# A change to a kernel

A Trainium2 kernel in raw Bass. Each change is traced through the code before it is run; then its result is given, and at the end why.

## The inputs

From the reference program:

~~~python
D_MODEL = 1024
BATCH = 1
SEQ = 256
DEPTH = 2
N_MIXERS = 2
N_A = (DEPTH + 1) // 2
N_B = DEPTH // 2
EPS = 1e-6
A_HEADS = 4
A_DQK = D_MODEL // 8
A_DV = D_MODEL // 4
A_CHUNK = 64
A_TOK = 2 * A_HEADS * A_DQK + 2 * A_HEADS * A_DV + 2 * A_HEADS
B_HEADS = 16
B_KV_HEADS = 2
B_GROUP = B_HEADS // B_KV_HEADS
B_HD = D_MODEL // 16
B_WINDOW = 128
B_BLOCK = 128
B_TOK = (B_HEADS + 2 * B_KV_HEADS) * B_HD
ROT_DIM = B_HD // 4
ROPE_THETA = 500000.0
N_MEM = 256
M_HEADS = 4
M_HD = D_MODEL // 8
M_Q = M_HEADS * M_HD
A_IN = A_TOK + M_Q
B_IN = B_TOK + M_Q
A_OUT = A_HEADS * A_DV + M_Q
B_OUT = B_HEADS * B_HD + M_Q
D_FF = 256 * ((8 * D_MODEL // 3 + 255) // 256)
HEAD_DIM = 64
BLOCK_Q = 128
NORM_EPS = 1e-6
MLA_HEADS = 8
MLA_Q_RANK = 256
MLA_KV_RANK = 128
MLA_NOPE = 64
MLA_ROPE = 32
MLA_V = 64
ROPE_BASE = 10000.0
DIFF_HEADS = 4
DIFF_QK = 64
DIFF_V = 2 * DIFF_QK
DIL_CONFIGS = ((128, 1), (512, 4), (2048, 16))
DIL_GROUPS = len(DIL_CONFIGS)
DIL_HEADS_PER_GROUP = 4
def setup_inputs(seed=0):
    out = dict(first_inputs(seed))
    for name, value in second_inputs(seed + 1).items():
        if name != "x":
            out[name + "_2"] = value
    return out
def setup_inputs(seed=0):
    import zlib
    import numpy as np
    out = dict(_drawn_inputs(seed))
    spreads = {}
    factors = {'mem_norm_g': 7.283,
     'xa_q_norm_g': 8.0,
     'xa_k_norm_g': 8.0,
     'a_h_norm_g': 2.908,
     'b_q_norm_g': 8.0,
     'b_k_norm_g': 8.0,
     'b_sinks': 38.272,
     'ev_cq_g_2': 5.752,
     'ev_ckv_g_2': 3.177,
     'ev_lam_k2_2': 34.456,
     'ffn_conv_b_2': 5.046,
     'ev_lam_q1_2': 8.0,
     'ev_lam_k1_2': 8.0,
     'ev_subln_g_2': 8.0,
     'ev_post_g_2': 3.341,
     'od_pre_g_2': 3.13,
     'od_post_g_2': 3.967,
     'ffn_post_g_2': 2.774}
    for name, (base, spread) in spreads.items():
        noise = np.random.default_rng([zlib.crc32(name.encode()), seed]).standard_normal(out[name].shape)
        drawn = base * np.exp(spread * noise) if base else spread * noise
        out[name] = __import__('jax').numpy.asarray(drawn.astype(out[name].dtype))
    for name, factor in factors.items():
        out[name] = (out[name] * factor).astype(out[name].dtype)
    return out
~~~

## The kernel

This version passes the check below. Parts that the changes do not touch are left out, as marked.

~~~python
from contextlib import ExitStack
import numpy as np
import concourse.bass as bass
from concourse import mybir
F32 = mybir.dt.float32
F32R = mybir.dt.float32r
I32 = mybir.dt.int32
ALU = mybir.AluOpType
ACT = mybir.ActivationFunctionType
AX = mybir.AxisListType.X
P = 128
D = 1024
# ... lines 13 to 17 left out
BANK = 512
# ... lines 19 to 31 left out
LATE_SCALED = ("ffn1_0", "mix_a", "ffn2_0", "ffn1_1", "mix_b", "ffn2_1", "mix_e", "mix_o", "conv_0", "conv_1")
SIZES = [P * s for _, sizes in STAGE_UNITS for s in sizes]
OFFSETS = np.concatenate([[0], np.cumsum(SIZES)]).astype(int) * P
FIRST_UNIT = {}
# ... lines 36 to 42 left out
def split_below(split, c, cnt, upto):
    while cnt.split < min(upto, c.units):
        split(c, cnt.split, None)
        cnt.split += 1
def split_hi(c, u, turn):
    step = 0 if turn is None else turn[0] * turn[1]
# ... lines 49 to 55 left out
def split_lo(c, u, turn):
    step = 0 if turn is None else turn[0] * turn[1]
# ... lines 58 to 60 left out
        last = c.dve.tensor_tensor(c.wlo[:, slot, s], c.wraw[:, raw, s], c.whi[:, slot, s].bitcast(F32), ALU.subtract)
# ... lines 62 to 93 left out
    step = 0 if turn is None else turn[0] * turn[1]
# ... lines 95 to 100 left out
def load_stage(c, name, sizes):
    u, end = FIRST_UNIT[name], FIRST_UNIT[name] + len(sizes)
# ... lines 103 to 122 left out
        last = pe.matmul(out, a, b, start=start and i == 0, stop=stop and i == 2, skip_group_check=skip)
# ... lines 124 to 126 left out
    pe.matmul(bank, w_hi, x_both, start=k == 0, stop=False)
# ... lines 128 to 131 left out
def first_products_pe(c, cnt, banks, u, ready, late, groups=None, operands=None):
# ... lines 133 to 144 left out
        for g, (first, n) in enumerate(groups or ()):
# ... lines 146 to 150 left out
def feature_sums_pe(c, sq, first, counted=None):
# ... lines 152 to 159 left out
        last = c.pe.matmul(c.ps_sum[:, P:T], c.mean_d[:, :], v[:, P:T], start=False, stop=True).then_inc(c.sum_done, 1)
# ... lines 161 to 201 left out
    for g, (first, n) in enumerate(groups):
# ... lines 203 to 218 left out
def post_norm_dve(c, cnt, kind, gain, half=False):
# ... lines 220 to 225 left out
        first, n = groups[g]
        return v[:, first:first + n, :]
    def scaled(g):
        both = c.inv[:, :].unsqueeze(1).to_broadcast([P, groups[g][1], T])
# ... lines 230 to 234 left out
        first, n = groups[g]
# ... lines 236 to 267 left out
    act_step(c, cnt, c.act.activation(dst, src, ACT.Ln, bias=c.eps[:, 0:1]))
# ... lines 269 to 306 left out
    pe, u0, g0 = c.pe, FIRST_UNIT[name], cnt.out
# ... lines 308 to 311 left out
        step = 0 if turn is None else turn * 4
# ... lines 313 to 342 left out
        bank = c.ps_gemm[:, (g0 + n) % 4, :]
# ... lines 344 to 353 left out
    cnt.out = g0 + KD
# ... lines 355 to 362 left out
def ffn_act(c, cnt, name, conv, after, ahead):
    act, u0, g0 = c.act, FIRST_UNIT[name], cnt.out
# ... lines 365 to 378 left out
    def rounded(j, turn, step):
        act.wait_ge(c.hid_ready, NF * cnt.ffn + j + 1 + step)
        act.activation(c.h_flat[:, hidden_slice(turn, j, 0)], c.hid[:, j % 2, :], ACT.Copy).then_inc(c.hid_hi_ready, 1)
    def hidden(j, turn):
        step = 0 if turn is None else turn * 4
# ... lines 384 to 386 left out
        if conv is None:
            act.wait_ge(c.unit_done, u0 + j + 1 + step)
# ... lines 389 to 392 left out
        if conv is None:
            b = (g0 + 2 * j) % 4
            act.activation(c.cv[:, j % 2, :, :], c.ps_gemm[:, b:b + 2, T:2 * T], ACT.Copy).then_inc(c.rest_ready, 1)
# ... lines 396 to 417 left out
    u0, g0 = u0 + NF, g0 + (NF if conv is not None else 2 * NF)
    for n in range(KD):
# ... lines 420 to 428 left out
        act.activation(c.sq[:, n % 2, :], after[:, n * T:(n + 1) * T], ACT.Square).then_inc(c.sq_ready, 1)
# ... lines 430 to 432 left out
    cnt.out = g0 + KD
    cnt.sq += KD
    cnt.split = min(u0 + 2 * KD + 1, c.units)
# ... lines 436 to 439 left out
def ffn_dve(c, cnt, name, conv, src, gain, ahead, post):
    dve, u0, g0 = c.dve, FIRST_UNIT[name], cnt.out
# ... lines 442 to 448 left out
    def rest(j, turn):
        step = 0 if turn is None else turn * 4
        dve.wait_ge(c.hid_hi_ready, NF * cnt.ffn + j + 1 + step)
        hi, lo = c.h_flat[:, hidden_slice(turn, j, 0)], c.h_flat[:, hidden_slice(turn, j, 1)]
        dve.tensor_tensor(lo, c.hid[:, j % 2, :], hi.bitcast(F32), ALU.subtract).then_inc(c.hid_lo_ready, 1)
# ... lines 454 to 456 left out
    def convolved(j, turn):
        step = 0 if turn is None else turn * 4
        m = NF * cnt.conv + j
        bank = c.ps_gemm[:, (g0 + j) % 4, :].rearrange("p (s t) -> p s t", t=T)
        dve.wait_ge(c.unit_done, u0 + j + 1 + step)
# ... lines 462 to 478 left out
    def summed(j, turn):
        step = 0 if turn is None else turn * 4
# ... lines 481 to 486 left out
        dve.tensor_tensor(v, c.ps_gemm[:, b:b + 2, 0:T], v, ALU.add).then_inc(c.bank_free, 2)
# ... lines 488 to 507 left out
    u0, g0 = u0 + NF, g0 + (NF if conv is not None else 2 * NF)
    for n in range(KD):
# ... lines 510 to 513 left out
        dve.wait_ge(c.unit_done, u0 + 2 * n + 2)
        bank = c.ps_gemm[:, (g0 + n) % 4, :]
# ... lines 516 to 538 left out
    cnt.out = g0 + KD
    cnt.sq += KD
    cnt.split = min(u0 + 2 * KD + 1, c.units)
# ... lines 542 to 567 left out
def dve_step(c, cnt, ins):
    cnt.step += 1
    ins.then_inc(c.dve_steps, 1)
    c.dve.wait_ge(c.dve_steps, cnt.step)
# ... lines 572 to 576 left out
def bank_of(c, g):
    return c.ps_gemm[:, g % 4, :]
def feature_tiles_pe(c, cnt, u, tiles, ks, x_hi, x_lo, ready=None, done=True, late=False, groups=None):
# ... lines 580 to 592 left out
    if done:
        last.then_inc(c.unit_done, 1)
def token_unit_pe(c, u, banks, width, ks, per, part, x_hi, x_lo, first_block=0, tts=(0, 1)):
    c.pe.wait_ge(c.lo_ready, u + 1)
    for tt in tts:
# ... lines 598 to 603 left out
    if tts[-1]:
        last.then_inc(c.unit_done, 1)
def token_tiles_pe(c, cnt, u, units, width, ks, x_hi, x_lo, first_block=0):
# ... lines 607 to 609 left out
def split_for(split, c, cnt, u):
    split_below(split, c, cnt, u + 1 + SPLIT)
def take(c, cnt, u, dst, src_cols, scale=None, tt=None):
    split_for(split_lo, c, cnt, u)
    c.dve.wait_ge(c.unit_done, u + 1)
# ... lines 615 to 617 left out
    else:
        both = c.inv[:, :].unsqueeze(1).to_broadcast([P, 2, T])
# ... lines 620 to 626 left out
def copy_out(c, cnt, u, dst):
    split_for(split_lo, c, cnt, u)
    c.dve.wait_ge(c.unit_done, u + 1)
    c.dve.tensor_copy(dst, bank_of(c, cnt.out)).then_inc(c.bank_free, 1)
# ... lines 631 to 633 left out
    for tt in range(2):
        last = c.pe.transpose(c.ps_t[:, tt:tt + 1], c.inv[0:1, tt * P:(tt + 1) * P], c.ident[0:1, 0:1])
    last.then_inc(c.inv_turned, 1)
    cnt.columns += 1
def inverse_columns_dve(c, cnt):
    cnt.columns += 1
    c.dve.wait_ge(c.inv_turned, cnt.columns)
    c.dve.tensor_copy(c.inv_col[:, :], c.ps_t[:, 0:2]).then_inc(c.inv_columns, 1)
    c.dve.wait_ge(c.inv_columns, cnt.columns)
def head_squares_act(c, cnt, src, ready, value):
    c.act.wait_ge(ready, value)
    if cnt.hn:
        c.act.wait_ge(c.hn_sum, cnt.hn)
    c.act.activation(c.hsq[:, 0:src.shape[-1]], src, ACT.Square).then_inc(c.hn_sq, 1)
    cnt.hn += 1
def head_inverse_act(c, cnt, width):
    c.act.wait_ge(c.hn_sum, cnt.hi + 1)
    if cnt.hi:
        c.act.wait_ge(c.hn_used, cnt.hi)
    inverse_root_act(c, cnt, c.hinv[:, 0:width], c.ps_sum[:, 0:width]).then_inc(c.hn_inv, 1)
    cnt.hi += 1
def head_sum_pe(c, cnt, mean, width, parts=1):
    c.pe.wait_ge(c.hn_sq, cnt.hn + 1)
    if cnt.hn:
        c.pe.wait_ge(c.hn_inv, cnt.hn)
    c.pe.wait_ge(c.inv_ready, cnt.norm)
    for i in range(parts):
        last = c.pe.matmul(c.ps_sum[:, 0:width], mean[:, :], c.hsq[:, i * width:(i + 1) * width],
                           start=i == 0, stop=i == parts - 1)
    last.then_inc(c.hn_sum, 1)
    cnt.hn += 1
def head_inverse_dve(c, cnt):
    cnt.hn += 1
    c.dve.wait_ge(c.hn_inv, cnt.hn)
# ... lines 668 to 680 left out
def scores_pe(c, job, n, bank):
    if job.needs is not None:
        c.pe.wait_ge(*job.needs)
    for first, ident, bias, fresh in job.bias:
        cols = bias.shape[1] if len(bias.shape) == 2 else bias.shape[1] * bias.shape[2]
        out = bank[:, first:first + cols]
        if len(bias.shape) == 3:
            out = out.rearrange("p (h w) -> p h w", w=bias.shape[2])
        c.pe.matmul(out, ident, bias, start=fresh, stop=False, skip_group_check=True)
    for first, width, pairs in job.scores:
        for a, (q, k) in enumerate(pairs):
            last = c.pe.matmul(bank[:, first:first + width], q, k, start=a == 0 and not job.bias, stop=a == len(pairs) - 1,
                               skip_group_check=bool(job.bias))
    if job.swapped:
        last.then_inc(c.rows_done, 1)
        c.pe.wait_ge(c.rows_done, job.swapped[0])
        for first, width, q, k in job.swapped[1]:
            last = c.pe.matmul(bank[:, first:first + width], q, k, start=False, stop=True, skip_group_check=True)
    last.then_inc(c.scores_ready, 1)
def turn_bank(c, cnt, two):
    return c.ps_gemm[:, two, :] if two and cnt.turn % 2 else c.ps_t
def turn_pe(c, cnt, job, n, g, two=0):
    c.pe.wait_ge(c.probs_ready, n + 1)
    c.pe.wait_ge(c.turned_taken, cnt.turn - 1 if two else cnt.turn)
    bank = turn_bank(c, cnt, two)
    for b in range(4 * g, min(4 * g + 4, job.blocks)):
        last = c.pe.transpose(bank[:, b % 4 * P:(b % 4 + 1) * P], prob_block(c, job, n % 3, b), c.ident[:, :])
    last.then_inc(c.turned, 1)
    cnt.turn += 1
def values_pe(c, cnt, job, bank, taken=None, turned=None):
    c.pe.wait_ge(c.turned_taken, cnt.turn if taken is None else taken)
    turned = c.pt if turned is None else turned
    for view, terms in job.values:
# ... lines 714 to 721 stand in the diff
    c.act.wait_ge(c.max_ready, n + 1)
    if n >= 3:
        c.act.wait_ge(c.values_done, n - 2)
    s, w = n % 3, job.width
    if job.sink is not None:
        c.act.activation(c.small[:, s, 48:48 + job.heads], c.small[:, s, 48:48 + job.heads], ACT.Exp)
    for h in range(job.heads):
        last = c.act.activation(c.ss[:, s, h * w:(h + 1) * w], bank[:, h * job.stride:h * job.stride + w], ACT.Exp,
                                scale=job.scale if job.rows is None else job.rows[0][h],
                                bias=c.small[:, s, 16 + h:17 + h], accum_out=c.small[:, s, 32 + h:33 + h])
    last.then_inc(c.exp_ready, 1)
def turned_act(c, cnt, job, n, g, two=0, dst=None):
    if n and g == 0 and dst is None:
        c.act.wait_ge(c.values_done, n)
    w = min(4, job.blocks - 4 * g) * P
    c.act.wait_ge(c.turned, cnt.turn + 1)
    c.act.activation((c.pt if dst is None else dst)[:, 4 * g * P:4 * g * P + w], turn_bank(c, cnt, two)[:, 0:w], ACT.Copy).then_inc(c.turned_taken, 1)
    cnt.turn += 1
def outputs_act(c, cnt, job, n, bank):
    if job.raw is not None:
        return
    rows, y0, tiles, tok = job.y
    c.act.wait_ge(c.values_done, n + 1)
    src = bank[rows, 0:tiles * P].rearrange("p (n t) -> p n t", t=P)
    c.act.activation(c.y_hi[rows, y0:y0 + tiles, tok:tok + P], src, ACT.Copy).then_inc(c.y_hi_ready, 1)
    cnt.yh += 1
def maxima_dve(c, cnt, job, n, bank):
    dve, s, h = c.dve, n % 3, job.heads
    dve.wait_ge(c.scores_ready, n + 1)
    m, nm, sd = (c.small[:, s, a:a + h] for a in (0, 16, 48))
    heads = bank[:, 0:h * job.stride].rearrange("p (h w) -> p h w", w=job.stride)[:, :, 0:job.width]
    dve_step(c, cnt, dve.tensor_reduce(m, heads, AX, ALU.max))
    if job.rows is not None:
        m, nm, sd = (v.rearrange("p (r i) -> p r i", r=2) for v in (m, nm, sd))
        dve_step(c, cnt, dve.tensor_tensor(nm, m, job.rows[1], ALU.mult))
        dve_step(c, cnt, dve.tensor_tensor(nm, nm, job.rows[2], ALU.min))
        dve.tensor_tensor(sd, job.sink, nm, ALU.add).then_inc(c.max_ready, 1)
    else:
        dve.tensor_scalar(nm, m, -job.scale, None, ALU.mult).then_inc(c.max_ready, 1)
def rounded_act_copy(c, twin, v):
    c.act.activation(twin, v, ACT.Copy).then_inc(c.rounded, 1)
# ... lines 763 to 765 left out
def divide_dve(c, cnt, job, n):
    dve, s, h, w = c.dve, n % 3, job.heads, job.width
    dve.wait_ge(c.exp_ready, n + 1)
    den, sd = (c.small[:, s, a:a + h] for a in (32, 48))
    v3 = c.ss[:, s, 0:job.cols].rearrange("p (h w) -> p h w", w=w)
    if job.sink is not None:
        dve_step(c, cnt, dve.tensor_tensor(den, den, sd, ALU.add))
# ... lines 773 to 777 left out
    if job.differ:
        dve_step(c, cnt, ins)
        first, second = c.ss[:, s, 0:job.kept], c.ss[:, s, job.kept:job.cols]
        ins = dve.tensor_tensor(first, first, second, ALU.add)
    ins.then_inc(c.probs_ready, 1)
def outputs_dve(c, cnt, job, n, bank):
    if job.raw is None:
        rows, y0, tiles, tok = job.y
        c.dve.wait_ge(c.y_hi_ready, cnt.yh + 1)
        src = bank[rows, 0:tiles * P].rearrange("p (n t) -> p n t", t=P)
        c.dve.tensor_tensor(c.y_lo[rows, y0:y0 + tiles, tok:tok + P], src,
                            c.y_hi[rows, y0:y0 + tiles, tok:tok + P].bitcast(F32),
                            ALU.subtract).then_inc(c.values_taken, 1)
        cnt.yh += 1
    else:
# ... lines 793 to 817 stand in the diff
        if after is not None and i < end - 3:
            after(i)
    n = cnt.job + end - 2
    for g in range(jobs[end - 2].groups):
        turn_pe(c, cnt, jobs[end - 2], n, g, 1)
    taken = cnt.turn
    if after is not None:
# ... lines 825 to 845 stand in the diff
        outputs_act(c, cnt, job, n, c.ps_gemm[:, 0, :])
        if after is not None:
            after(i)
    n = cnt.job + end - 1
    for g in range(jobs[end - 1].groups):
        turned_act(c, cnt, jobs[end - 1], n, g, 1, last_turned(c, n))
# ... lines 852 to 876 stand in the diff
            divide_dve(c, cnt, jobs[i + 2], n + 2)
        outputs_dve(c, cnt, job, n, c.ps_gemm[:, 0, :])
        if after is not None:
            after(i)
# ... lines 881 to 887 stand in the diff
def memory_jobs(c):
    jobs = []
    for tt in range(2):
        t = slice(tt * P, (tt + 1) * P)
# ... lines 892 to 896 left out
def pair(v, i):
    return v[:, 2 * i:2 * i + 2, :].rearrange("p h t -> p (h t)")
# ... lines 899 to 901 left out
def normed_queries_dve(c, cnt, i):
    head_inverse_dve(c, cnt)
    v = pair(c.mq, i)
    c.dve.scalar_tensor_tensor(v, v, c.qk_gain[:, 0:1], c.hinv[:, 0:2 * T], ALU.mult, ALU.mult).then_inc(c.hn_used, 1)
def normed_keys_dve(c, cnt, i):
    head_inverse_dve(c, cnt)
    v = pair(c.mem_k, i)
    c.dve.tensor_tensor(v, v, c.hinv[:, 0:2 * T], ALU.mult).then_inc(c.hn_used, 1)
def project_pe(c, cnt, u0, ks, y_ready, first=0):
# ... lines 911 to 914 left out
def project_act(c, cnt, u0, ks, src, ahead=False):
# ... lines 916 to 919 left out
    for n in range(0, KD, wide):
# ... lines 921 to 923 left out
        bank = bank_of(c, cnt.out)
        cnt.out += 1
        for k in range(n, n + wide):
            if src is c.x:
                c.act.wait_ge(c.bank_free, cnt.out)
            else:
                c.act.wait_ge(c.unit_done, u + 1)
# ... lines 931 to 943 left out
def project_dve(c, cnt, u0, ks, post=None, ahead=None):
    per = OUT_TILES[ks]
    wide = min(per, 2)
    for n in range(0, KD, wide):
        u = u0 + n // per
        last = u0 + (KD - 1) // per
# ... lines 950 to 957 left out
        c.dve.wait_ge(c.unit_done, u + 1)
        bank = bank_of(c, cnt.out)[:, 0:wide * T]
# ... lines 960 to 974 left out
        c.dve.tensor_tensor(c.x2[:, s], c.x2[:, s], bank, ALU.add).then_inc(c.bank_free, 1)
# ... lines 976 to 990 left out
def memory_pe(c, cnt):
    bank = next_bank(c, cnt)
# ... lines 993 to 999 left out
    last.then_inc(c.unit_done, 1)
# ... lines 1001 to 1009 left out
def early_hi_act(c, cnt, dst, src, gain, first=None):
# ... lines 1011 to 1019 left out
def early_lo_dve(c, cnt, dst, src, hi, gain, first=None):
    for k in range(KD):
# ... lines 1022 to 1025 left out
        c.dve.scalar_tensor_tensor(dst[:, k, :], src[:, k, :], c.gains[:, gain + k:gain + k + 1],
                                   hi[:, k, :].bitcast(F32), ALU.mult, ALU.subtract).then_inc(c.xlo_ready, 1)
# ... lines 1028 to 1045 left out
def memory_dve(c, cnt, gain, x_gain):
    c.dve.memset(c.eps[:, :], EPS).then_inc(c.filled, 1)
# ... lines 1048 to 1062 left out
    c.dve.wait_ge(c.unit_done, 4)
    for mt in range(2):
        c.dve.tensor_scalar(c.mem_v[:, mt, :], bank_of(c, cnt.out), c.inv_col[:, mt:mt + 1], None, ALU.mult).then_inc(c.bank_free, 1)
# ... lines 1066 to 1076 left out
def mix_a_pe(c, cnt, a):
    pe, u0 = c.pe, FIRST_UNIT["mix_a"]
# ... lines 1079 to 1092 left out
    jobs, n, banks = memory_jobs(c), cnt.job, []
# ... lines 1094 to 1097 left out
    def weighted_values(side):
        for tt, h in OUTPUTS[side]:
            if side and h == 2 and tt:
                pe.wait_ge(c.turned_taken, cnt.turn)
            if side and h == 3 and tt:
                pe.wait_ge(c.values_taken, cnt.job)
# ... lines 1104 to 1116 left out
    pe.wait_ge(c.hn_used, cnt.hn)
# ... lines 1118 to 1120 left out
    pe.wait_ge(c.exp_ready, n + 1)
# ... lines 1122 to 1124 left out
    pe.wait_ge(c.inv_columns, cnt.columns)
    for tt in range(2):
# ... lines 1127 to 1130 left out
    pe.wait_ge(c.exp_ready, n + 2)
    for h in range(A_HEADS):
        last = pe.matmul(c.ps_s[:, h * T:(h + 1) * T], c.one_row[0:4, h, :], a.neg_m[0:4, :], start=True, stop=True)
# ... lines 1134 to 1149 left out
        last = pe.matmul(c.ps_s[:, h * P:(h + 1) * P], a.k[:, h, P:T], a.q[:, h, P:T], start=True, stop=True)
# ... lines 1151 to 1159 left out
    pe.wait_ge(c.values_taken, n + 1)
# ... lines 1161 to 1171 left out
    for t in range(2):
        parts.append(next_bank(c, cnt))
        pe.wait_ge(c.lo_ready, u0 + 14 + t + 1)
        pe.wait_ge(c.values_taken, cnt.job)
# ... lines 1176 to 1183 left out
    for t in range(2):
        out_part(t, parts[t], range(4, 8)).then_inc(c.unit_done, 1)
    project_pe(c, cnt, u0 + 14, 12, (c.a_y_split, 4), 2)
def mix_a_act(c, cnt, a):
    act, u0 = c.act, FIRST_UNIT["mix_a"]
    inverse_act(c, cnt)
    act.dma_start(a.norm_gain, c.dram["a_norm"].to_broadcast([P, D])).then_inc(c.a_gain_in, 16)
    g0 = cnt.out
# ... lines 1192 to 1203 left out
    jobs, n, ring = memory_jobs(c), cnt.job, cnt.out + 6
# ... lines 1205 to 1207 left out
    def output_gates(chunk):
        act.wait_ge(c.inv_columns, cnt.columns)
        for tt in range(2):
            act.wait_ge(c.unit_done, u0 + 10 + 2 * chunk)
# ... lines 1212 to 1236 left out
        for i, (tt, h) in enumerate(OUTPUTS[side], 4 * side):
# ... lines 1238 to 1247 left out
        for tt in range(2):
# ... lines 1249 to 1263 left out
    dve, u0 = c.dve, FIRST_UNIT["mix_a"]
# ... lines 1265 to 1277 left out
    bank = bank_of(c, cnt.out)
# ... lines 1279 to 1295 left out
    jobs, n = memory_jobs(c), cnt.job
    def values(chunk):
        for tt in range(2):
# ... lines 1299 to 1301 left out
        for tt in range(2):
# ... lines 1303 to 1317 left out
    for tt in range(2):
# ... lines 1319 to 1324 left out
        last = dve.tensor_scalar(a.w0[:, h, :], c.ps_s[:, h * T:(h + 1) * T], a.g_col[:, h:h + 1], 0.0, ALU.add, ALU.min)
    for h in range(A_HEADS):
        last = dve.tensor_scalar(a.w1[:, h, :], c.ps_s[:, h * T + P:(h + 1) * T], a.g_col[:, 4 + h:5 + h], 0.0,
                                 ALU.add, ALU.min)
# ... lines 1329 to 1347 left out
        for tt in range(2):
# ... lines 1349 to 1353 left out
        for i, (tt, h) in enumerate(OUTPUTS[side], 4 * side):
# ... lines 1355 to 1367 left out
        for tt, h in OUTPUTS[side]:
# ... lines 1369 to 1410 left out
    b.eps = room.take(1)
# ... lines 1412 to 1422 left out
    jobs = []
# ... lines 1424 to 1448 left out
        chunk, tt = divmod(step - 1, 2)
        c.pe.wait_ge(c.b_heads_ready, chunk + 2)
        tiles_ = [(tt, 4 * chunk + i) for i in range(4)]
    for j, (tt, i) in enumerate(tiles_):
        src = b.qk[:, tt, 2 * i:2 * i + 2, :].rearrange("p h d -> p (h d)")
        last = c.pe.transpose(bank[:, j * P:(j + 1) * P], src, c.ident[:, :])
    last.then_inc(c.b_turned, 1)
def turned_heads_act(c, b, step, bank):
# ... lines 1457 to 1462 left out
    chunk, tt = divmod(step - 1, 2)
    c.act.activation(b.q[:, 4 * chunk:4 * chunk + 4, tt * P:(tt + 1) * P], bank.rearrange("p (n t) -> p n t", t=P),
                     ACT.Copy).then_inc(c.b_turned_taken, 1)
def mix_b_pe(c, cnt, b):
    pe, u0, g0 = c.pe, FIRST_UNIT["mix_b"], cnt.out
# ... lines 1468 to 1471 left out
    jobs, windows, n, banks = memory_jobs(c), window_jobs(c, b), cnt.job, []
# ... lines 1473 to 1485 left out
    pe.wait_ge(c.hn_used, cnt.hn)
    pe.wait_ge(c.exp_ready, n)
    scores_pe(c, jobs[0], n, c.ps_s)
    unit(2)
    pe.wait_ge(c.exp_ready, n + 1)
    scores_pe(c, jobs[1], n + 1, c.ps_s)
    unit(3)
    pe.wait_ge(c.inv_columns, cnt.columns)
# ... lines 1494 to 1503 left out
    pe.wait_ge(c.exp_ready, n + 2)
# ... lines 1505 to 1508 left out
    pe.wait_ge(c.values_taken, n + 1)
# ... lines 1510 to 1512 left out
    pe.wait_ge(c.values_taken, n + 2)
    turn_heads_pe(c, b, 3, c.ps_sum)
    cnt.job += 2
    def after(i):
        if i == 0:
            pe.wait_ge(c.b_turned_taken, 4)
            turn_heads_pe(c, b, 4, c.ps_sum)
# ... lines 1520 to 1522 left out
def mix_b_act(c, cnt, b):
    act, u0 = c.act, FIRST_UNIT["mix_b"]
# ... lines 1525 to 1529 left out
    g0 = cnt.out
    jobs, windows, n = memory_jobs(c), window_jobs(c, b), cnt.job
    cnt.columns += 1
    def first_queries():
        act.wait_ge(c.inv_columns, cnt.columns)
        act.wait_ge(c.unit_done, u0 + 5)
        act.wait_ge(c.bank_free, g0 + 4)
        for tt in range(2):
# ... lines 1538 to 1540 left out
        first, heads = ((16, 2), (0, 8), (8, 8))[step]
# ... lines 1542 to 1594 left out
    def between(i):
        turned_heads_act(c, b, 3, c.ps_sum)
        roots(2)
    def after(i):
        if i == 0:
            turned_heads_act(c, b, 4, c.ps_sum)
        split_for(split_hi, c, cnt, u0 + 6)
    attention_act(c, cnt, windows, after, between, 1)
    project_act(c, cnt, u0 + 7, 12, c.x, True)
def mix_b_dve(c, cnt, b, gain):
    dve, u0, g0 = c.dve, FIRST_UNIT["mix_b"], cnt.out
    inverse_dve(c, cnt)
    jobs, windows, n = memory_jobs(c), window_jobs(c, b), cnt.job
# ... lines 1608 to 1610 left out
    def turned(step, first, heads, tables_):
# ... lines 1612 to 1619 left out
        dve.tensor_tensor(x2, r[2], r[3], ALU.add).then_inc(c.b_heads_ready, 1)
    def sums(step):
# ... lines 1622 to 1624 left out
        dve.tensor_reduce(v, b.sq[:, 0:2 * heads * B_HD].rearrange("p (h d) -> p h d", d=B_HD), AX, ALU.add).then_inc(c.b_roots_in, 1)
# ... lines 1626 to 1635 left out
    for tt in range(2):
# ... lines 1637 to 1660 left out
        last = dve.tensor_tensor(b.tables[table].rearrange("p (s d) -> p s d", s=2), angle.rearrange("p (s d) -> p s d", s=2), g, ALU.mult)
    dve_step(c, cnt, last)
    dve.wait_ge(c.unit_done, u0 + 3)
# ... lines 1664 to 1689 left out
    dve.wait_ge(c.unit_done, u0 + 7)
# ... lines 1691 to 1696 left out
    def between(i):
        if i == 1:
            sums(2)
        else:
            negative_rows(2)
# ... lines 1702 to 1784 left out
def mix_e_pe(c, cnt, e):
# ... lines 1786 to 1799 left out
    pe.wait_ge(c.hn_inv, cnt.hn)
    pe.matmul(c.ps_sum[:, 0:2], c.ones[0:64, :], e.pair[0:64, :], start=True, stop=True).then_inc(c.e_lambda_dots, 1)
    pe.wait_ge(c.bank_free, cnt.out - 2)
    pe.wait_ge(c.exp_ready, cnt.job)
    pe.wait_ge(c.rounded, 4)
    scores_pe(c, jobs[0], cnt.job, c.score_banks[cnt.job % 2])
    token_unit_pe(c, u0 + 8, banks, 4 * P, KD, KD // 2, 1, c.xhi, c.xlo)
# ... lines 1807 to 1813 stand in the diff
    values_pe(c, cnt, jobs[0], c.ps_sum)
    cnt.job += 1
    pe.wait_ge(c.e_ready, 1)
# ... lines 1817 to 1824 stand in the diff
    c.pool.wait_ge(c.inv_ready, NORMS.index(name) + 1)
    for buf in buffers:
        c.pool.memset(buf, 0.0).then_inc(c.zeroed, 1)
def mix_e_act(c, cnt, e):
# ... lines 1829 to 1834 left out
    def latent_hi(k):
        act.wait_ge(c.e_latent_ready, k + 1)
        act.activation(c.lat_hi[:, k, :], e.latent[:, k, :], ACT.Copy).then_inc(c.e_latent_hi, 1)
    split_for(split_hi, c, cnt, u0 + 1)
    head_squares_act(c, cnt, e.latent[:, 0:2, :].rearrange("p k t -> p (k t)"), c.bank_free, g0 + 1)
    split_for(split_hi, c, cnt, u0 + 2)
    head_inverse_act(c, cnt, T)
    head_squares_act(c, cnt, e.latent[:, 2, :], c.bank_free, g0 + 2)
    split_for(split_hi, c, cnt, u0 + 3)
# ... lines 1844 to 1848 left out
    rounded_act_copy(c, e.mask_r, e.mask)
    split_for(split_hi, c, cnt, u0 + 4)
    latent_hi(2)
    split_below(split_hi, c, cnt, u0 + 10)
    jobs = differential_jobs(c, e) + latent_jobs(c, e)
# ... lines 1854 to 1875 stand in the diff
    inverse_dve(c, cnt)
    def copies(u, pieces, late=True):
        split_below(split_lo, c, cnt, min(u + 3, u0 + 11))
        dve.wait_ge(c.unit_done, u + 1)
        bank = bank_of(c, cnt.out)
        for dst, rows, cols in pieces:
            src = bank[rows, cols]
            if not late:
                last = dve.tensor_copy(dst, src)
            elif cols == both:
                last = dve.tensor_tensor(dst.rearrange("p (k t) -> p k t", t=T), src.rearrange("p (k t) -> p k t", t=T),
                                         c.inv[rows, :].unsqueeze(1).to_broadcast([P, 2, T]), ALU.mult)
            else:
                last = dve.tensor_tensor(dst, src, c.inv[rows, :], ALU.mult)
        last.then_inc(c.bank_free, 1)
        cnt.out += 1
    every, one, two, both = slice(0, P), slice(0, T), slice(T, 2 * T), slice(0, 2 * T)
    flat = lambda v: v.rearrange("p k t -> p (k t)")
    keys = lambda h, cols: [(e.dk[:, h, :], every, cols)]
    def latent(k):
        dve.scalar_tensor_tensor(e.latent[:, k, :], e.latent[:, k, :], c.gains[:, G_CQ + k:G_CQ + k + 1],
                                 c.hinv[:, 0:T], ALU.mult, ALU.mult).then_inc(c.e_latent_ready, 1)
        if k:
            dve.wait_ge(c.e_latent_ready, k + 1)
            dve.tensor_copy(e.pair[:, 0:1], c.eps[:, 0:1]).then_inc(c.hn_used, 1)
    def latent_lo(k):
        dve.wait_ge(c.e_latent_hi, k + 1)
        dve.tensor_tensor(c.lat_lo[:, k, :], e.latent[:, k, :], c.lat_hi[:, k, :].bitcast(F32),
                          ALU.subtract).then_inc(c.e_latent_lo, 1)
# ... lines 1905 to 1917 left out
    copies(u0 + 4, [(e.dq[:, 3, :], every, one)] + keys(0, two))
    latent_lo(2)
    copies(u0 + 5, keys(1, one) + keys(2, two))
    dve.wait_ge(c.e_tables_in, 16 * 5)
    dve.wait_ge(c.hn_used, cnt.hn)
    pairs = e.lam[0:64, :].rearrange("p (a b) -> p a b", b=2)
    dve.tensor_tensor(e.pair[0:64, :], pairs[:, :, 0], pairs[:, :, 1], ALU.mult).then_inc(c.e_lambda_rows, 1)
    copies(u0 + 6, keys(3, one))
    dve_step(c, cnt, dve.tensor_tensor(e.latent[:, 3, :], e.latent[:, 3, :], e.cos, ALU.mult))
    dve_step(c, cnt, dve.tensor_tensor(e.turned, e.turned, e.sin, ALU.mult))
    dve_step(c, cnt, dve.tensor_tensor(e.latent[:, 3, :], e.latent[:, 3, :], e.turned, ALU.add))
# ... lines 1929 to 1931 left out
    split_below(split_lo, c, cnt, u0 + 10)
    jobs = differential_jobs(c, e) + latent_jobs(c, e)
    maxima_dve(c, cnt, jobs[0], cnt.job, c.score_banks[cnt.job % 2])
    dve.wait_ge(c.e_lambda_exp, 1)
    dve_step(c, cnt, dve.tensor_tensor(c.neg_lambda[:, :], e.dots[:, 1:2], e.dots[:, 0:1], ALU.subtract))
    dve_step(c, cnt, dve.tensor_scalar(c.neg_lambda[:, :], c.neg_lambda[:, :], -float(E_LAMBDA), None, ALU.add))
    dve.wait_ge(c.unit_done, u0 + 9)
    for tt in range(2):
# ... lines 1940 to 1975 stand in the diff
    o = Core()
    s = Space(c.spare[9, "hi"], c.spare[9, "lo"], c.room, c.xn2, c.mem_k2, c.mem_v2)
    o.keep = s.take(6 * T)
    o.k = s.cube(6, T)
# ... lines 1980 to 1992 left out
def dilated_jobs(c, o):
    jobs = []
    for blk, heads in ((0, 2), (1, 1)):
# ... lines 1996 to 1998 left out
        for j0 in range(0, 4, heads):
            if blk:
                pieces = [(0, j0, slice(0, 2)), (BANK, j0, slice(2, 3))]
# ... lines 2002 to 2016 left out
def mix_o_pe(c, cnt, o):
    pe, u0, g0 = c.pe, FIRST_UNIT["mix_o"], cnt.out
    for i in range(8):
# ... lines 2020 to 2023 left out
        if i == 2:
            pe.wait_ge(c.bank_free, g0 + 2)
            pe.wait_ge(c.exp_ready, cnt.job)
# ... lines 2027 to 2063 left out
    pe.wait_ge(c.inv_columns, cnt.columns)
# ... lines 2065 to 2068 left out
def mix_o_act(c, cnt, o):
# ... lines 2070 to 2078 left out
    flat = o.bias_r.rearrange("p s j g t -> p (s j g t)")
# ... lines 2080 to 2088 left out
    act.activation(c.y_hi[:, 2:4, :], bank_of(c, cnt.out).rearrange("p (n t) -> p n t", t=P), ACT.Copy).then_inc(c.o_y_hi, 1)
# ... lines 2090 to 2092 left out
def mix_o_dve(c, cnt, o, gain):
    dve, u0 = c.dve, FIRST_UNIT["mix_o"]
    inverse_dve(c, cnt)
    flat = lambda v: v.rearrange("p k t -> p (k t)")
# ... lines 2097 to 2102 left out
    def values(chunk):
        split_below(split_lo, c, cnt, u0 + 11 + 2 * chunk)
        dve.wait_ge(c.unit_done, u0 + 10 + 2 * chunk)
# ... lines 2106 to 2147 left out
    dve.tensor_tensor(c.y_lo[:, 2:4, :], bank_of(c, cnt.out).rearrange("p (n t) -> p n t", t=P),
                      c.y_hi[:, 2:4, :].bitcast(F32), ALU.subtract).then_inc(c.bank_free, 1)
# ... lines 2150 to 2174 left out
ROOM = 6700
G_XA = len(NORMS) * KD
G_CQ, G_CKV, G_SUB = G_XA + 4, G_XA + 6, G_XA + 7
GAINS = G_XA + 8
class Counts:
# ... lines 2180 to 2186 stand in the diff
    def take(self, n):
        for r in self.regions:
            if r[1] + n <= r[0].shape[1]:
                r[1] += n
                self.last = r
# ... lines 2192 to 2198 left out
def space_a(c):
    a = Core()
    room, rows = Space(c.room), Space(c.spare[12, "hi"], c.spare[12, "lo"])
# ... lines 2202 to 2217 left out
def build(nc, h):
    ctx = ExitStack()
    with ctx:
        c = Core()
        def sb(name, cols, dt=F32):
            return ctx.enter_context(nc.sbuf_tensor("s_" + name, [P, cols], dt))
# ... lines 2224 to 2274 left out
        c.ps_sum = ctx.enter_context(nc.psum_tensor("ps_sum", [P, BANK], F32))
        def sem(name):
            return ctx.enter_context(nc.semaphore(name))
# ... lines 2278 to 2285 left out
        c.unit_done = sem("unit_done")
# ... lines 2287 to 2319 left out
        c.hn_used = sem("hn_used")
# ... lines 2321 to 2323 left out
        c.exp_ready = sem("exp_ready")
# ... lines 2325 to 2329 left out
        c.values_taken = sem("values_taken")
# ... lines 2331 to 2365 left out
        c.e_latent_ready = sem("e_latent_ready")
        c.e_latent_hi = sem("e_latent_hi")
        c.e_latent_lo = sem("e_latent_lo")
        c.e_lambda_rows = sem("e_lambda_rows")
        c.e_lambda_dots = sem("e_lambda_dots")
# ... lines 2371 to 2376 stand in the diff
        c.o_z_taken = sem("o_z_taken")
        c.o_abs_ready = sem("o_abs_ready")
        c.o_soft_ready = sem("o_soft_ready")
        c.o_keep_ready = sem("o_keep_ready")
        c.o_after_done = sem("o_after_done")
# ... lines 2382 to 2410 left out
        def _(sp):
            c.sp = sp
            load_first_half(c, 0)
            for k in range(0, KD, 2):
                sp.dma_start(c.mem[:, k:k + 2, :], h["mem"][:, k:k + 2, :]).then_inc(c.mem_in[k // 2], 16)
# ... lines 2416 to 2459 left out
        def _(dve):
            c.dve, cnt = dve, Counts()
            for name in stages:
# ... lines 2463 to 2467 left out
                else:
                    ahead = gain[following[name]] if following[name] in LATE_SCALED else None
# ... lines 2470 to 2473 left out
def columns(w, cols):
# ... lines 2475 to 2569 left out
~~~

## The check

Each version is built for the chip and then run in the instruction-level simulator with its race detector on. The run must end, and the outputs must be finite and agree with the reference within bounds. A version can fail by a data race, a semaphore race, a deadlock, NaN or inf, wrong values, a read of memory that it has not written, or a refusal by the build. The simulator fills memory that was never written with NaN and refuses most reads of bytes that still belong to an earlier tile.

## Change 1, to the kernel above

~~~diff
--- before.py
+++ after.py
@@ -714,8 +714,10 @@
         for a, (v, b) in enumerate(terms):
             last = c.pe.matmul(view(bank), v, turned[:, b * P:(b + 1) * P], start=a == 0, stop=a == len(terms) - 1)
     last.then_inc(c.values_done, 1)
-def own_bank(c, n):
-    return c.score_banks[n % 2][:, 0:BANK]
+def score_bank(c, cnt, n):
+    return c.score_banks[(n + cnt.flip) % 2]
+def own_bank(c, cnt, n):
+    return score_bank(c, cnt, n)[:, 0:BANK]
 def last_turned(c, n):
     return c.ss[:, (n - 1) % 3, :]
 def exps_act(c, job, n, bank):
@@ -793,25 +795,17 @@
         c.dve.wait_ge(c.values_done, n + 1)
         dst, tiles = job.raw
         c.dve.tensor_copy(dst, bank[:, 0:tiles * P].rearrange("p (n t) -> p n t", t=P)).then_inc(c.values_taken, 1)
-def first_scores_pe(c, cnt, jobs):
-    pe = c.pe
-    if cnt.out:
-        pe.wait_ge(c.bank_free, cnt.out)
-    if cnt.job:
-        pe.wait_ge(c.exp_ready, cnt.job)
-    for i in range(2):
-        scores_pe(c, jobs[i], cnt.job + i, c.score_banks[(cnt.job + i) % 2])
 def attention_pe(c, cnt, jobs, after=None):
     pe, end = c.pe, len(jobs)
     pe.wait_ge(c.exp_ready, cnt.job + 1)
-    scores_pe(c, jobs[2], cnt.job + 2, c.score_banks[cnt.job % 2])
+    scores_pe(c, jobs[2], cnt.job + 2, score_bank(c, cnt, cnt.job))
     for i, job in enumerate(jobs[:end - 2]):
         n = cnt.job + i
         for g in range(job.groups):
             turn_pe(c, cnt, job, n, g, 1)
         if i + 3 < end:
             pe.wait_ge(c.exp_ready, n + 2)
-            scores_pe(c, jobs[i + 3], n + 3, c.score_banks[(n + 1) % 2])
+            scores_pe(c, jobs[i + 3], n + 3, score_bank(c, cnt, n + 1))
         if n:
             pe.wait_ge(c.values_taken, n)
         values_pe(c, cnt, job, c.ps_gemm[:, 0, :])
@@ -825,21 +819,23 @@
         after(end - 3)
     for g in range(jobs[end - 1].groups):
         turn_pe(c, cnt, jobs[end - 1], n + 1, g, 1)
-    values_pe(c, cnt, jobs[end - 2], own_bank(c, n), taken)
-    values_pe(c, cnt, jobs[end - 1], own_bank(c, n + 1), None, last_turned(c, n + 1))
+    values_pe(c, cnt, jobs[end - 2], own_bank(c, cnt, n), taken)
+    values_pe(c, cnt, jobs[end - 1], own_bank(c, cnt, n + 1), None, last_turned(c, n + 1))
     cnt.job += end
     pe.wait_ge(c.values_taken, cnt.job)
-def attention_act(c, cnt, jobs, after=None, between=None, first=0, last=None):
+def attention_act(c, cnt, jobs, after=None, between=None, first=0, last=None, ahead=None):
     end = len(jobs)
     for i in range(first, 2):
-        exps_act(c, jobs[i], cnt.job + i, c.score_banks[(cnt.job + i) % 2])
+        exps_act(c, jobs[i], cnt.job + i, score_bank(c, cnt, cnt.job + i))
         if between is not None:
             between(i)
     for i, job in enumerate(jobs[:end - 2]):
         n = cnt.job + i
         for g in range(job.groups):
             turned_act(c, cnt, job, n, g, 1)
-        exps_act(c, jobs[i + 2], n + 2, c.score_banks[n % 2])
+        exps_act(c, jobs[i + 2], n + 2, score_bank(c, cnt, n))
+        if ahead is not None:
+            ahead(i)
         if i == end - 3:
             for g in range(jobs[end - 2].groups):
                 turned_act(c, cnt, jobs[end - 2], n + 1, g, 1)
@@ -852,25 +848,25 @@
     if last is not None:
         last()
     for i in (end - 2, end - 1):
-        outputs_act(c, cnt, jobs[i], cnt.job + i, own_bank(c, cnt.job + i))
+        outputs_act(c, cnt, jobs[i], cnt.job + i, own_bank(c, cnt, cnt.job + i))
         if after is not None:
             after(i)
     cnt.job += end
 def attention_dve(c, cnt, jobs, after=None, between=None, first=0, middle=None, last=None):
     end = len(jobs)
     for i in range(first, 2):
-        maxima_dve(c, cnt, jobs[i], cnt.job + i, c.score_banks[(cnt.job + i) % 2])
+        maxima_dve(c, cnt, jobs[i], cnt.job + i, score_bank(c, cnt, cnt.job + i))
         if between is not None:
             between(i)
     divide_dve(c, cnt, jobs[0], cnt.job)
     if between is not None:
         between(2)
-    maxima_dve(c, cnt, jobs[2], cnt.job + 2, c.score_banks[cnt.job % 2])
+    maxima_dve(c, cnt, jobs[2], cnt.job + 2, score_bank(c, cnt, cnt.job))
     for i, job in enumerate(jobs[:end - 2]):
         n = cnt.job + i
         divide_dve(c, cnt, jobs[i + 1], n + 1)
         if i + 3 < end:
-            maxima_dve(c, cnt, jobs[i + 3], n + 3, c.score_banks[(n + 1) % 2])
+            maxima_dve(c, cnt, jobs[i + 3], n + 3, score_bank(c, cnt, n + 1))
         else:
             if middle is not None:
                 middle()
@@ -881,7 +877,7 @@
     if last is not None:
         last()
     for i in (end - 2, end - 1):
-        outputs_dve(c, cnt, jobs[i], cnt.job + i, own_bank(c, cnt.job + i))
+        outputs_dve(c, cnt, jobs[i], cnt.job + i, own_bank(c, cnt, cnt.job + i))
         if after is not None:
             after(i)
     cnt.job += end
@@ -1807,7 +1803,10 @@
     feature_tiles_pe(c, cnt, u0 + 9, 8, 2, c.lat_hi, c.lat_lo, (c.e_latent_lo, 1))
     pe.wait_ge(c.inv_columns, cnt.columns)
     turn_pe(c, cnt, jobs[0], cnt.job, 0)
+    cnt.flip = 1
+    scores_pe(c, jobs[1], cnt.job + 1, score_bank(c, cnt, cnt.job + 1))
     pe.wait_ge(c.e_latent_lo, 3)
+    pe.wait_ge(c.e_copied, 2)
     feature_tiles_pe(c, cnt, u0 + 10, 4, 1, c.lat_hi[:, 2:3, :], c.lat_lo[:, 2:3, :], done=False)
     token_tiles_pe(c, cnt, u0 + 10, 1, 4 * P, 1, c.lat_hi[:, 2:3, :], c.lat_lo[:, 2:3, :], first_block=4)
     pe.wait_ge(c.e_lambda_exp, 1)
@@ -1817,8 +1816,11 @@
     def after(i):
         if i in (1, 2):
             head_sum_pe(c, cnt, c.mean_128, 2 * T)
-    first_scores_pe(c, cnt, jobs[1:])
+    pe.wait_ge(c.bank_free, cnt.out - 2)
+    pe.wait_ge(c.e_copied, 4)
+    scores_pe(c, jobs[2], cnt.job + 1, score_bank(c, cnt, cnt.job + 1))
     attention_pe(c, cnt, jobs[1:], after)
+    cnt.flip = 0
     pe.wait_ge(c.e_y_lo, 2)
     project_pe(c, cnt, u0 + 11, 8, (c.values_taken, cnt.job))
 def zero_keys(c, name, buffers):
@@ -1854,22 +1856,31 @@
     act.wait_ge(c.e_lambda_dots, 1)
     act.activation(e.dots, c.ps_sum[:, 0:2], ACT.Exp).then_inc(c.e_lambda_exp, 1)
     exps_act(c, jobs[0], cnt.job, c.score_banks[cnt.job % 2])
+    split_below(split_hi, c, cnt, u0 + 11)
+    turned_act(c, cnt, jobs[0], cnt.job, 0)
+    act.wait_ge(c.unit_done, u0 + 10)
+    for i in range(2):
+        act.activation(e.qn[:, 2 * i:2 * i + 2, :].rearrange("p k t -> p (k t)"), bank_of(c, g0 + 9 + i),
+                       ACT.Copy).then_inc(c.e_copied, 1)
     split_below(split_hi, c, cnt, u0 + 12)
-    turned_act(c, cnt, jobs[0], cnt.job, 0)
-    cnt.out += 9 + 8
     first = cnt.job
     cnt.job += 1
+    cnt.flip = 1
+    exps_act(c, jobs[1], cnt.job, score_bank(c, cnt, cnt.job))
+    act.wait_ge(c.unit_done, u0 + 11)
+    for tt in range(2):
+        act.activation(e.v[:, tt, :], bank_of(c, g0 + 15 + tt), ACT.Copy).then_inc(c.e_copied, 1)
+    cnt.out += 9 + 8
     def after(i):
-        split_for(split_hi, c, cnt, u0 + 10)
-        if i in (1, 2):
+        if i == 0:
+            head_squares_act(c, cnt, pair(e.out, 0), c.values_taken, first + 2)
+        else:
             head_inverse_act(c, cnt, 2 * T)
-        if i in (0, 1):
-            head_squares_act(c, cnt, pair(e.out, i), c.values_taken, first + 2 + i)
-    def last():
-        for i in range(2):
-            act.wait_ge(c.hn_used, cnt.hi - 1 + i)
-            act.activation(c.y_hi[:, 4 + 2 * i:6 + 2 * i, :], e.out[:, 2 * i:2 * i + 2, :], ACT.Copy).then_inc(c.e_y_hi, 1)
-    attention_act(c, cnt, jobs[1:], after, last=last)
+    def ahead(i):
+        if i == 2:
+            head_squares_act(c, cnt, pair(e.out, 1), c.values_taken, first + 3)
+    attention_act(c, cnt, jobs[1:], lambda i: after(i) if i < 3 else None, None, 1, None, ahead)
+    cnt.flip = 0
     project_act(c, cnt, u0 + 11, 8, c.xn)
 def mix_e_dve(c, cnt, e, gain):
     dve, u0 = c.dve, FIRST_UNIT["mix_e"]
@@ -1940,36 +1951,46 @@
         dve.tensor_scalar(e.dv[:, tt, :], bank_of(c, cnt.out), c.inv_col[:, tt:tt + 1], None, ALU.mult).then_inc(c.bank_free, 1)
         cnt.out += 1
     divide_dve(c, cnt, jobs[0], cnt.job)
-    for i in range(2):
-        copies(u0 + 9, [(flat(e.qn[:, 2 * i:2 * i + 2, :]), every, both)], False)
+    split_below(split_lo, c, cnt, u0 + 11)
+    dve.wait_ge(c.unit_done, u0 + 10)
+    cnt.out += 2
     for dst, table in ((e.qr, e.cos), (e.qs, e.sin)):
         bank = bank_of(c, cnt.out).rearrange("p (k t) -> p k t", t=T)
         dve.tensor_tensor(dst, bank, table.unsqueeze(1).to_broadcast([P, 2, T]), ALU.mult).then_inc(c.bank_free, 1)
         cnt.out += 1
-    dve.wait_ge(c.bank_free, cnt.out)
-    dve_step(c, cnt, dve.tensor_tensor(e.qr, e.qr, e.qs, ALU.add))
+    dve.wait_ge(c.bank_free, cnt.out - 2)
+    dve.tensor_tensor(e.qr, e.qr, e.qs, ALU.add)
+    dve.wait_ge(c.e_copied, 2)
+    dve.tensor_copy(e.pair[:, 0:1], c.eps[:, 0:1]).then_inc(c.bank_free, 2)
+    cnt.flip = 1
+    maxima_dve(c, cnt, jobs[1], cnt.job + 1, score_bank(c, cnt, cnt.job + 1))
     split_below(split_lo, c, cnt, u0 + 12)
+    dve.wait_ge(c.unit_done, u0 + 11)
     for i in range(2):
-        copies(u0 + 10, [(flat(e.kn[:, 2 * i:2 * i + 2, :]), every, both)], False)
-    for tt in range(2):
-        copies(u0 + 10, [(e.v[:, tt, :], every, slice(0, 4 * P))], False)
+        dve.tensor_copy(flat(e.kn[:, 2 * i:2 * i + 2, :]), bank_of(c, cnt.out)).then_inc(c.bank_free, 1)
+        cnt.out += 1
+    cnt.out += 2
     dve.tensor_scalar(c.qk_gain[:, :], c.gains[:, G_SUB:G_SUB + 1], float(1 - E_LAMBDA), None, ALU.mult).then_inc(c.e_ready, 1)
     dve.wait_ge(c.e_ready, 1)
-    outputs_dve(c, cnt, jobs[0], cnt.job, c.ps_sum)
+    first = cnt.job
     cnt.job += 1
+    def between(i):
+        if i == 1:
+            outputs_dve(c, cnt, jobs[0], first, c.ps_sum)
+            dve.wait_ge(c.e_copied, 4)
+            dve.tensor_copy(e.pair[:, 0:1], c.eps[:, 0:1]).then_inc(c.bank_free, 2)
     def normed(i):
         head_inverse_dve(c, cnt)
         v = pair(e.out, i)
         dve.scalar_tensor_tensor(v, v, c.qk_gain[:, 0:1], c.hinv[:, 0:2 * T], ALU.mult, ALU.mult).then_inc(c.hn_used, 1)
-    def after(i):
-        split_for(split_lo, c, cnt, u0 + 10)
-    def last():
-        normed(1)
-        for i in range(2):
-            dve.wait_ge(c.e_y_hi, i + 1)
-            dve.tensor_tensor(c.y_lo[:, 4 + 2 * i:6 + 2 * i, :], e.out[:, 2 * i:2 * i + 2, :],
-                              c.y_hi[:, 4 + 2 * i:6 + 2 * i, :].bitcast(F32), ALU.subtract).then_inc(c.e_y_lo, 1)
-    attention_dve(c, cnt, jobs[1:], after, middle=lambda: normed(0), last=last)
+        dve.wait_ge(c.hn_used, cnt.hn)
+        hi = c.y_hi[:, 4 + 2 * i:6 + 2 * i, :]
+        dve.tensor_copy(hi, e.out[:, 2 * i:2 * i + 2, :]).then_inc(c.e_y_hi, 1)
+        dve.wait_ge(c.e_y_hi, i + 1)
+        dve.tensor_tensor(c.y_lo[:, 4 + 2 * i:6 + 2 * i, :], e.out[:, 2 * i:2 * i + 2, :], hi.bitcast(F32),
+                          ALU.subtract).then_inc(c.e_y_lo, 1)
+    attention_dve(c, cnt, jobs[1:], None, between, 1, lambda: normed(0), lambda: normed(1))
+    cnt.flip = 0
     project_dve(c, cnt, u0 + 11, 8, c.gain_of["mix_e_post"])
 O_GROUPS = ((128, 1), (512, 4), (2048, 16))
 def space_o(c):
@@ -2180,7 +2201,7 @@
     def __init__(self):
         self.split = self.out = self.norm = self.sq = self.xn = self.ffn = self.late = self.wide = self.conv = self.post = 0
         self.group = self.gained = self.unscaled = 0
-        self.hn = self.hi = self.job = self.turn = self.yh = self.mem = self.step = self.columns = 0
+        self.hn = self.hi = self.job = self.turn = self.yh = self.mem = self.step = self.columns = self.flip = 0
 class Space:
     def __init__(self, *regions):
         self.regions = [[r, 0] for r in regions]
@@ -2371,6 +2392,7 @@
         c.e_lambda_exp = sem("e_lambda_exp")
         c.e_ready = sem("e_ready")
         c.e_y_hi = sem("e_y_hi")
+        c.e_copied = sem("e_copied")
         c.e_y_lo = sem("e_y_lo")
         c.o_tables_in = sem("o_tables_in")
         c.o_z_done = sem("o_z_done")
~~~

### Trace

1. Hunks in order.
- `score_bank` and `own_bank` gain `cnt`; index is `(n + cnt.flip) % 2`.
- `first_scores_pe` is deleted; `attention_pe/act/dve` use `score_bank`; `attention_act` gains `ahead`.
- mix_e PE: `flip = 1`, scores of jobs[1] before unit u0+10, waits `e_copied` 2 and 4, scores of jobs[2] later.
- mix_e ACT: copies of `e.qn` and `e.v` out of PSUM, `exps_act` of jobs[1] moved up, `head_squares_act` of pair 1 moved to `ahead(2)`, `y_hi` copies removed.
- mix_e DVE: the `qn` and `v` copies go, `bank_free` rises by 2 in their place, jobs[0] output moves into `between(1)`, `normed` writes `y_hi` and `y_lo`.
- `Counts.flip` and semaphore `e_copied` are added.

2. Bank numbering. ACT uses `bank_of(c, g0 + 9 + i)` and `g0 + 15 + tt`, then `cnt.out += 9 + 8`. DVE: `cnt.out += 2` (9, 10), qr and qs (11, 12), kn (13, 14), `+= 2` (15, 16). PE issues unit 9 as eight tiles over four banks, then four feature tiles (13, 14), then two token tiles (15, 16). The three engines agree at g0+17.

3. `bank_free` totals. Before unit 9 it is g0+9. qr and qs give g0+11; `then_inc(c.bank_free, 2)` gives g0+13; kn gives g0+15; `between(1)` gives g0+17. The total matches the former eight increments, all from DVE in its order.

4. Can PE overwrite a qn bank, since g0+11 is reached by qr and qs while ACT may still read banks 9 and 10? Bank 13 shares a slot with bank 9. PE has `pe.wait_ge(c.e_copied, 2)` before unit u0+10, and ACT raises that after each copy. Banks 15 and 16 reuse 11 and 12; DVE lifts the count past g0+11 only after both multiplies. The overwrite is excluded.

5. RAW on `e.qr`: `dve.wait_ge(c.bank_free, cnt.out - 2)` has cnt.out = g0+13, so it waits for g0+11, both products finished. The add itself carries no increment. PE reads `qr` for latent jobs only after `pe.wait_ge(c.bank_free, cnt.out - 2)` = g0+15, raised by later DVE instructions on what the Trainium skill's PSUM page calls a strict FIFO queue. FIFO alone is not a visibility promise: the Vector page warns that the tail of a write can be stale for the very next operation. Here, between the add and the increment that reaches g0+15, which sits on the second 512-wide kn copy, stand the `e.pair` copy, the maxima, splits and the first kn copy, with waits on other engines. PE's wait is for an increment on a later DVE compute instruction, and that covers the earlier add.

6. Operands. `e.qn` pairs flatten to 512 columns against a 512-column bank; `e.v[:, tt, :]` was filled from `slice(0, 4 * P)`, also 512. ScalarE may read PSUM and write SBUF. ACT waits `unit_done` u0+10 for unit u0+9 and u0+11 for unit u0+10, the right counts.

7. Score banks, with n0 = first. jobs[0] uses parity n0; PE writes jobs[1] at n0+1 with flip 1, so the same pair of banks. Is jobs[0] finished there? `turn_pe(c, cnt, jobs[0], ...)` just ahead waits `probs_ready`, which follows `exp_ready` in `divide_dve`. The bank is read out by then. jobs[0] was already scored there while the projections ran through `ps_gemm`, so jobs[1] can sit there during unit u0+10. DVE calls `score_bank(cnt.job + 1)` before its increment, ACT `score_bank(cnt.job)` after; both are n0+1.

8. jobs[2] is n0+2 in the other pair. PE waits g0+15 (kn read) and `e_copied` 4 (v read), so all four projection banks are empty. `attention_pe` then waits `exp_ready` n0+2 before jobs[3] returns to jobs[1]'s bank. A middle trip, i=1: n = n0+2, scores for n0+5 into `score_bank(n0 + 3)`, the same parity, after `exp_ready` n0+4. Tail: `own_bank` picks each last job's own score bank, whose exponentials precede its turns. Parities hold.

9. jobs[0]'s output moved. Values go to `c.ps_sum`; the next writer is `head_sum_pe` at i=1, which waits for `hn_sq`, which needs `values_taken` first+2, beyond jobs[0]'s increment. PE's first loop trip waits `values_taken` n0+1, met in `between(1)`. DVE keeps the order jobs[0], jobs[1].

10. Deadlock in the prologue? PE: turn 0, scores 1, wait `e_copied` 2. ACT: turned 0, `unit_done` u0+10 (unit 9 is already issued), copies. DVE: multiplies, wait `e_copied` 2, +2, maxima 1 (scores 1 precede unit 10), wait unit 10. PE's unit 10 needs the +2, given before the maxima. ACT: exps 1 needs those maxima, then v. PE: `e_ready`, kn, `e_copied` 4, scores 2. DVE: maxima 2, then jobs[0]'s output. No cycle.

11. Deadlock in the loop, taking the old `(1, 2)` callbacks as fitting five remaining jobs, 0 to 4. ACT i=0: squares of pair 0 after `values_taken` first+2. PE after(1): sum. ACT i=1: inverse. ACT i=2: exps of 4, then `ahead(2)` squares pair 1 on first+3, given by DVE in trip 1. DVE trip 2: divide 3, `normed(0)` needing the inverse of trip 1. PE tail: turn 3, after(2) sum, needing ACT's `ahead(2)`, which stands before ACT's turns of 3. ACT after(2) inverse needs `hn_used` from `normed(0)`; DVE's output 2 needs ACT's `outputs_act`, which precedes after(2). `last` then runs `normed(1)`. Everything advances.

12. `normed`: the scaled write increments `hn_used` and DVE waits on it, copies to `y_hi`, waits `e_y_hi` i+1, subtracts. PE waits `e_y_lo` 2 before projecting. Is `y_hi` 4:8 shared with a live buffer, as it is now written one trip earlier? Its allocation is left out; latent outputs address it as `y_hi` too. DVE already filled matmul operands, so its rounded copy is no new kind of write.

13. Removed calls: `split_for(..., u0 + 10)` in `after`. Splits reach u0+12, covering the first projection unit; the split lines of `project_act` and `project_dve` are left out. The deleted helper's other callers, if any, are also unseen; mix_b enters attention with first=1.

14. Weighing: every bank handover traced has a wait. The riskiest access is PE's unit u0+10 over the qn banks read by ACT, closed by `pe.wait_ge(c.e_copied, 2)`. Residual risk lies in unseen aliasing and splits. The forecast is a pass.

Verdict before the run: it passes the check (chance of passing: 83 in 100).

### Result

The version passed the check. It also gave the right result on a Trainium2 chip.

## Why change 1 passed

A near version failed with a data race:

~~~text
PsumBankConflict: PSUM bank conflict (core 0): PE WRITE(ps_gemm) and the earlier Activation READ(ps_gemm) both use PSUM bank 3, partitions 0-31, and nothing orders them: the earlier instruction is Activation instruction #998 and engine PE is only synchronized with Activation instructions through #996.
Prior Instruction I-11472 : ACT Activation wait:S[unit_done]>=203 out=[dt.float32@spare_8_19_lo_51_set:[[2816, 128], [1, 512]]] in=[dt.float32@ps_gemm_set+1536:[[2048, 128], [1, 512]], 0, 1, 0] func=ActivationFunctionType.Copy  update:S[e_copied]++1
[cut]
~~~

From that version to this one:

~~~diff
--- before.py
+++ after.py
@@ -1807,4 +1807,5 @@
     scores_pe(c, jobs[1], cnt.job + 1, score_bank(c, cnt, cnt.job + 1))
     pe.wait_ge(c.e_latent_lo, 3)
+    pe.wait_ge(c.e_copied, 2)
     feature_tiles_pe(c, cnt, u0 + 10, 4, 1, c.lat_hi[:, 2:3, :], c.lat_lo[:, 2:3, :], done=False)
     token_tiles_pe(c, cnt, u0 + 10, 1, 4 * P, 1, c.lat_hi[:, 2:3, :], c.lat_lo[:, 2:3, :], first_block=4)
~~~

The easiest place to break was the handover of the `qn` banks. ScalarE now reads projection slots g0+9 and g0+10 into `e.qn`, but `bank_free` counts frees without naming a bank. VectorE raises it for slots 11 and 12 (`qr`, `qs`) first, so it reaches g0+10 and g0+11 while slots 9 and 10 may still be in use. Unit u0+10 opens with slots 13 and 14, which modulo 4 are the same banks as 9 and 10. The count alone therefore does not protect them; `pe.wait_ge(c.e_copied, 2)` does, since each copy raises `e_copied`.

The near version lacks only that line. Its message names a PE write and an ACT read of bank 3. The read's offset of 1536 elements is 3 × 512, its wait is `unit_done` at 203, and its update is `e_copied`. That is likely the copy with i = 0, with unit u0+10's slot 13 as the write; the message prints no PE instruction. In the old kernel VectorE copied `qn` first and raised `bank_free` in bank order, so the count sufficed.

The rule comes from the message and the Trainium skill's PSUM page: accesses by two engines to one bank and quadrant must be ordered. The near version on a chip: not run.

The trace in hindsight. The forecast was right. Step 4 decided it: it matched slot 13 with slot 9 and named the `e_copied` wait that the near version lacks. The bank wait inside `feature_tiles_pe` is left out, so what `bank_free` admits there is inferred. Step 11 guessed five remaining jobs, and steps 12 and 13 left aliasing of `y_hi` and the split lines open; the pass shows no fault from these in the run. The chip run gave the right result, which agrees with step 5's view of the `e.qr` add but does not prove every timing.

To carry over. When one reader of a ring of PSUM banks moves to another engine, check whether a shared free-count still rises in bank order, and find the wait that ties each reused bank to its new reader.
